# A change to a kernel

A Trainium2 kernel in Tile. Each change is traced through the code before it is run; then its result is given, and at the end why.

## The inputs

From the reference program:

~~~python
D_MODEL = 1024
BATCH = 1
SEQ = 512
DEPTH = 2
HEAD_DIM = 64
ROPE_THETA = 10000.0
NORM_EPS = 1e-6
PLE_DIM = 256
BLOCK = 128
A_HEADS = 8
IDX_HEADS = 8
IDX_DIM = 64
TOPK_MAX = 256
B_HEADS = 8
B_KV_HEADS = 2
B_WINDOW = 128
C_HEADS = 8
C_PATTERNS = ((128, 1), (512, 4), (2048, 16))
D_HEADS = 4
D_QK_DIM = 64
D_V_DIM = 128
A_WIDTH = A_HEADS * HEAD_DIM
B_WIDTH = B_HEADS * HEAD_DIM
C_WIDTH = C_HEADS * HEAD_DIM
D_WIDTH = D_HEADS * D_V_DIM
EVEN_SPLITS = (A_WIDTH, HEAD_DIM, HEAD_DIM, IDX_HEADS * IDX_DIM, IDX_DIM, IDX_HEADS, A_WIDTH,
               B_WIDTH, B_KV_HEADS * HEAD_DIM, B_KV_HEADS * HEAD_DIM, B_WIDTH)
ODD_SPLITS = (C_WIDTH, C_WIDTH, C_WIDTH, C_WIDTH,
              D_HEADS * 2 * D_QK_DIM, D_HEADS * 2 * D_QK_DIM, D_WIDTH, D_WIDTH)
kernel_name = 'hybrid_dsa_swa_dilated_diff_trunk'
~~~

The reference program's inputs, by name, type and shape:

~~~text
x: float32 [1, 512, 1024]
p: float32 [2, 1, 512, 256]
norm_gain: float32 [2, 1024]
w_in_even: float32 [1, 1024, 3016]
w_out_even: float32 [1, 1024, 1024]
a_q_gain: float32 [1, 64]
a_k_gain: float32 [1, 64]
idx_k_gain: float32 [1, 64]
b_q_gain: float32 [1, 64]
b_k_gain: float32 [1, 64]
b_sinks: float32 [1, 8]
w_in_odd: float32 [1, 1024, 4096]
w_out_odd: float32 [1, 1024, 1024]
c_q_gain: float32 [1, 64]
c_k_gain: float32 [1, 64]
d_q_gain: float32 [1, 64]
d_k_gain: float32 [1, 64]
d_lambda_q1: float32 [1, 64]
d_lambda_k1: float32 [1, 64]
d_lambda_q2: float32 [1, 64]
d_lambda_k2: float32 [1, 64]
d_subln_gain: float32 [1, 128]
ple_norm_gain: float32 [2, 1024]
w_ple_gate: float32 [2, 1024, 1024]
w_ple_proj: float32 [2, 256, 1024]
~~~

## The kernel

This version passes the check below. Lines that stand in the diff are not repeated here, as marked.

~~~python
import math
from contextlib import ExitStack
import numpy as np
import concourse.bass as bass
import concourse.tile as tile
from concourse import mybir
from concourse._compat import with_exitstack
F32 = mybir.dt.float32
F32R = mybir.dt.float32r
AF = mybir.ActivationFunctionType
ALU = mybir.AluOpType
AX = mybir.AxisListType
P = 128
T = 512
NT = T // P
D = 1024
NK = D // P
HD = 64
# ... lines 19 to 24 stand in the diff
EVEN = dict(aq=0, ak=512, av=576, iq=640, ik=1152, iw=1216, ag=1224, bq=1736, bk=2248, bv=2376, bg=2504)
ODD = dict(cq=0, ck=512, cv=1024, cg=1536, dq=2048, dk=2560, dv=3072, dg=3584)
@with_exitstack
def tile_trunk(ctx: ExitStack, tc: tile.TileContext, a: dict, out: bass.AP):
    nc = tc.nc
    PSUM = bass.MemoryType.PSUM
    const = ctx.enter_context(tc.tile_pool(name="const", bufs=1))
    sb = ctx.enter_context(tc.tile_pool(name="sb", bufs=2))
    ps = ctx.enter_context(tc.tile_pool(name="ps", bufs=1, space=PSUM))
    cnt = [0]
# ... lines 35 to 42 stand in the diff
        return ps.tile([P, 512], F32, name=uid("ob"), tag="ob", bufs=1)
    def slot(shape, dt=F32):
        return sb.tile(shape, dt, name=uid("slot"), tag="slot", bufs=5)
    def tmp(shape=(P, 512), tag="t", bufs=4, dt=F32):
        return sb.tile(list(shape), dt, name=uid(tag), tag=tag, bufs=bufs)
    def tiny(n, tag="tiny", bufs=8):
        return sb.tile([P, n], F32, name=uid(tag), tag=f"{tag}{n}", bufs=bufs)
    X = const.tile([P, NT, D], F32, name="X")
    xsrc = a["x"][0].rearrange("(t p) d -> p t d", p=P)
# ... lines 52 to 58 stand in the diff
    ident = const.tile([P, P], F32, name="ident")
    nc.sync.dma_start(out=ident, in_=a["c_ident"])
    cs = const.tile([P, NT, HD], F32, name="cs")
    nc.sync.dma_start(out=cs, in_=a["c_cos"].rearrange("(t p) d -> p t d", p=P))
    sn = const.tile([P, NT, HD], F32, name="sn")
    nc.sync.dma_start(out=sn, in_=a["c_sin"].rearrange("(t p) d -> p t d", p=P))
    mcausal = const.tile([P, T], F32, name="mcausal")
    nc.sync.dma_start(out=mcausal, in_=a["c_causal"])
    mhalf = const.tile([P, 8], F32, name="mhalf")
    nc.vector.memset(mhalf, -0.5)
    AT = const.tile([P, 2, NK, T], F32R, name="AT")
    Y = const.tile([P, NK, T], F32, name="Y")
    def hilo(hi, lo, src):
# ... lines 72 to 77 stand in the diff
            raw = sb.tile([P, 512], F32, name=uid("raw"), tag="raw", bufs=4)
            o = 0
            for src, w in parts:
                nc.sync.dma_start(out=raw[:, o:o + w], in_=src[kt * P:(kt + 1) * P, :])
                o += w
            w2 = sb.tile([P, 2, 512], F32R, name=uid("w2"), tag="w2", bufs=8)
# ... lines 84 to 89 stand in the diff
        act = AT if act is None else act
        banks = {}
        last = len(pieces) - 1
        def mms(t, i):
            kt, w2 = pieces[i]
            for c, (xa, wa) in enumerate(PASSES):
                nc.tensor.matmul(banks[t][:, :n], act[:, xa, kt, t * P:(t + 1) * P], w2[:, wa, :n],
                                 start=(i == 0 and c == 0), stop=(i == last and c == 2))
        if order == "kt":
            for t in tiles:
                banks[t] = mm_bank()
            for i in range(last + 1):
                for t in tiles:
                    mms(t, i)
            for t in tiles:
                evac(t, banks[t])
        else:
            for t in tiles:
                banks[t] = mm_bank()
# ... lines 109 to 115 stand in the diff
        for i, (kt, w2) in enumerate(pieces):
            for m in range(4):
# ... lines 118 to 128 stand in the diff
        rs = tiny(n)
        nc.gpsimd.tensor_tensor(out=rs, in0=e, in1=mhalf[:, :n], op=ALU.pow)
        return rs
    def norm_tile(t, g):
        h = sb.tile([P, D], F32, name=uid("h"), tag="h", bufs=1)
        ss = tiny(1)
        nc.scalar.activation(out=h, in_=X[:, t, :], func=AF.Square, scale=1.0 / 32.0, accum_out=ss)
        rs = rs_pow(ss, 1, EPS)
# ... lines 137 to 143 stand in the diff
            hs = slice(half * 4, half * 4 + 4)
            bv = b.rearrange("p (k n) -> p k n", k=4)
            hilo(AT[:, 0, hs, t * P:(t + 1) * P], AT[:, 1, hs, t * P:(t + 1) * P], bv)
    def rope_gain(src, qscale, name_bufs="tab"):
        tab = sb.tile([P, 2, NT, HD], F32, name=uid("tab"), tag="tab", bufs=4)
        g = sb.tile([P, 2, HD], F32, name=uid("gq"), tag="gq", bufs=2)
        nc.sync.dma_start(out=g[:, 0, :], in_=src.partition_broadcast(P))
        nc.sync.dma_start(out=g[:, 1, 0:32], in_=src[32:64].partition_broadcast(P))
        nc.sync.dma_start(out=g[:, 1, 32:64], in_=src[0:32].partition_broadcast(P))
        rope_table(tab[:, 0], tab[:, 1], g, qscale)
        return tab
    def rope_table(tc_, ts_, g, qscale):
        for tab, base, i in ((tc_, cs, 0), (ts_, sn, 1)):
            nc.vector.scalar_tensor_tensor(
                out=tab, in0=base, scalar=qscale,
                in1=g[:, i, :].unsqueeze(1).to_broadcast([P, NT, HD]), op0=ALU.mult, op1=ALU.mult)
    def rope(raw, nh, tabc, tabs, normed):
        if normed:
            sq = tmp()
            nc.scalar.activation(out=sq[:, :nh * HD], in_=raw, func=AF.Square)
            ss = tiny(nh)
            nc.vector.tensor_reduce(out=ss, in_=sq[:, :nh * HD].rearrange("p (h d) -> p h d", h=nh),
                                    axis=AX.X, op=ALU.add)
            rs = rs_pow(ss, nh, HD * EPS)
        else:
            rs = None
        t1 = tmp()
        t2 = tmp()
        nc.vector.tensor_tensor(out=t1[:, :nh * HD].rearrange("p (h d) -> p h d", h=nh),
                                in0=raw.rearrange("p (h d) -> p h d", h=nh), in1=tabc, op=ALU.mult)
        nc.vector.tensor_tensor(out=t2[:, :nh * HD].rearrange("p (h s d) -> p h s d", h=nh, s=2),
                                in0=raw.rearrange("p (h s d) -> p h s d", h=nh, s=2)[:, :, ::-1, :],
                                in1=tabs.rearrange("p h (s d) -> p h s d", s=2), op=ALU.mult)
        nc.vector.tensor_tensor(out=t1[:, :nh * HD], in0=t1[:, :nh * HD], in1=t2[:, :nh * HD], op=ALU.add)
        return t1, rs
    def head_evac(dst, tab, normed=True):
        def evac(t, bank):
            raw = tmp(tag="raww", bufs=2)
            nc.scalar.copy(out=raw, in_=bank)
            bc = [P, 8, HD]
            y, rs = rope(raw, 8, tab[0][:, t, :].unsqueeze(1).to_broadcast(bc),
                         tab[1][:, t, :].unsqueeze(1).to_broadcast(bc), normed)
            if normed:
# ... lines 187 to 211 stand in the diff
                mine = []
                for kb in range(nkb):
                    nc.tensor.transpose(b[:, o:o + P], prs[j][:, kb * P:(kb + 1) * P], ident)
                    mine.append(pt[:, o:o + P])
                    o += P
# ... lines 217 to 296 stand in the diff
                th = tmp()
                nc.scalar.activation(out=th, in_=bank, func=AF.Tanh, scale=0.5)
                nc.vector.scalar_tensor_tensor(out=th, in0=th, scalar=1.0, in1=pws[c][:, t, :],
                                               op0=ALU.add, op1=ALU.mult)
                xs = X[:, t, c * 512:(c + 1) * 512]
                nc.vector.scalar_tensor_tensor(out=xs, in0=th, scalar=0.5, in1=xs, op0=ALU.mult, op1=ALU.add)
# ... lines 303 to 309 stand in the diff
        norm_tile(t, gain)
    we = a["w_in_even"][0]
    def ecols(k):
        return cols(we, EVEN[k])
    iqT = slot([P, 4, T])
# ... lines 315 to 321 stand in the diff
        src = a[gname][0]
        nc.sync.dma_start(out=g[:, 0, :], in_=src.partition_broadcast(P))
        nc.sync.dma_start(out=g[:, 1, 0:32], in_=src[32:64].partition_broadcast(P))
        nc.sync.dma_start(out=g[:, 1, 32:64], in_=src[0:32].partition_broadcast(P))
        rope_table(ktab[:, 0, :, i, :], ktab[:, 1, :, i, :], g, sc)
    kTe = slot([P, 4, T])
    Ve = const.tile([P, NT, 200], F32, name="Ve")
    def small_evac(t, bank):
        raw = tmp(tag="raww", bufs=2)
        nc.scalar.copy(out=raw[:, :256], in_=bank[:, :256])
        nc.scalar.copy(out=Ve[:, t, :], in_=bank[:, 256:456])
        y, rs = rope(raw[:, :256], 4, ktab[:, 0, t], ktab[:, 1, t], True)
        z = tmp()
# ... lines 335 to 351 stand in the diff
            rel = tmp()
            nc.scalar.activation(out=rel[:, :n], in_=b[:, :n], func=AF.Relu)
            w = Ve[:, qb, 192 + h:193 + h]
            if h == 0:
                nc.vector.scalar_tensor_tensor(out=acc[:, :n], in0=rel[:, :n], scalar=w, in1=causal(qb),
                                               op0=ALU.mult, op1=ALU.subtract)
            else:
                nc.vector.scalar_tensor_tensor(out=acc[:, :n], in0=rel[:, :n], scalar=w, in1=acc[:, :n],
                                               op0=ALU.mult, op1=ALU.add)
        return acc
    def select(qb, acc):
        n = (qb + 1) * P
        for _ in range(TOPK // 8):
            m8 = tiny(8, tag="m8", bufs=2)
            nc.vector.max(out=m8, in_=acc[:, :n])
            nc.vector.match_replace(out=acc[:, :n], in_to_replace=m8, in_values=acc[:, :n], imm_value=GONE)
        nc.vector.tensor_scalar(out=acc[:, :n], in0=acc[:, :n], scalar1=0.5 * GONE, scalar2=BIG,
                                op0=ALU.is_gt, op1=ALU.mult)
        return acc
    tab_bq = rope_gain(a["b_q_gain"][0], -1.0)
    tab_aq = rope_gain(a["a_q_gain"][0], -1.0)
    mwin = sb.tile([P, T], F32, name="mwin", tag="mk2", bufs=1)
    nc.sync.dma_start(out=mwin[:, :256], in_=a["c_window"])
# ... lines 375 to 421 stand in the diff
    def ocols(k):
        return cols(wd, ODD[k])
    tab_ck = rope_gain(a["c_k_gain"][0], 8.0)
    tab_cq = rope_gain(a["c_q_gain"][0], -1.0)
    tab_dk = rope_gain(a["d_k_gain"][0], 8.0)
    tab_dq = rope_gain(a["d_q_gain"][0], -1.0)
    mdil = sb.tile([P, T], F32, name="mdil", tag="mk2", bufs=1)
    nc.sync.dma_start(out=mdil, in_=a["c_dilated"])
    lq = tmp((P, 4, HD))
    for i, k in enumerate(("d_lambda_q1", "d_lambda_k1", "d_lambda_q2", "d_lambda_k2")):
        nc.sync.dma_start(out=lq[:, i, :], in_=a[k][0].partition_broadcast(P))
    lqv = lq.rearrange("p (u v) d -> p u v d", u=2)
    nc.vector.tensor_tensor(out=lqv[:, :, 0, :], in0=lqv[:, :, 0, :], in1=lqv[:, :, 1, :], op=ALU.mult)
    ld = const.tile([P, 2], F32, name="ld")
    nc.vector.tensor_reduce(out=ld, in_=lqv[:, :, 0, :], axis=AX.X, op=ALU.add)
    nc.scalar.activation(out=ld, in_=ld, func=AF.Exp)
    neglam = const.tile([P, 1], F32, name="neglam")
    nc.vector.tensor_tensor(out=neglam, in0=ld[:, 1:2], in1=ld[:, 0:1], op=ALU.subtract)
# ... lines 440 to 446 stand in the diff
        return evac
    ckT = slot([P, 4, T])
# ... lines 449 to 457 stand in the diff
    def attend_d(qb):
# ... lines 459 to 511 stand in the diff
    dkT = slot([P, 4, T])
    proj_tok(wdk, head_evac(dkT, (tab_dk[:, 0], tab_dk[:, 1])))
    wdv = weights(ocols("dv"), range(NK))
# ... lines 515 to 558 stand in the diff
    ang = np.arange(T, dtype=np.float32)[:, None] * inv[None, :].astype(np.float32)
    cos, sin = np.cos(ang).astype(np.float32), np.sin(ang).astype(np.float32)
    p = np.arange(P)[:, None]
    c = np.arange(T)[None, :]
    delta = 3 * P + p - c
    causal = np.where(delta >= 0, 0.0, BIG).astype(np.float32)
    mult = (delta <= 128).astype(np.int64) + (delta % 4 == 0) + (delta % 16 == 0)
    ok = (delta >= 0) & (mult > 0)
    dilated = np.where(ok, -np.log(np.maximum(mult, 1)), BIG).astype(np.float32)
    dist = p + P - np.arange(2 * P)[None, :]
    window = np.where((dist >= 0) & (dist < 128), 0.0, BIG).astype(np.float32)
    return {
        "c_ident": np.eye(P, dtype=np.float32),
        "c_cos": np.ascontiguousarray(np.concatenate([cos, cos], axis=1)),
        "c_sin": np.ascontiguousarray(np.concatenate([-sin, sin], axis=1)),
        "c_causal": causal,
        "c_dilated": dilated,
        "c_window": window,
    }
def kernel(**inputs):
    import concourse.bacc as bacc
    from concourse.bass_utils import run_bass_kernel_spmd
    nc = bacc.Bacc("TRN2", target_bir_lowering=False, num_devices=1)
    host = {k: np.ascontiguousarray(v) for k, v in inputs.items()}
    host.update(_constants())
    arrays, aps = {}, {}
    for name, arr in host.items():
        arrays[f"in_{name}_dram"] = arr
        aps[name] = nc.dram_tensor(f"in_{name}_dram", arr.shape, mybir.dt.from_np(arr.dtype), kind="ExternalInput").ap()
    out = nc.dram_tensor("out_0_dram", (1, T, D), F32, kind="ExternalOutput").ap()
    with tile.TileContext(nc) as tc:
        tile_trunk(tc, aps, out)
    r = run_bass_kernel_spmd(nc, [arrays], core_ids=[0])
    return r.results[0]["out_0_dram"]
~~~

## The check

Each version is built for the chip and then run in the instruction-level simulator with its race detector on. The run must end, and the outputs must be finite and agree with the reference within bounds. A version can fail by a data race, a semaphore race, a deadlock, NaN or inf, wrong values, a read of memory that it has not written, or a refusal by the build. The simulator fills memory that was never written with NaN and refuses most reads of bytes that still belong to an earlier tile. Tile gives a tile its slot at its first write; tiles of one tag take their slots in the order in which the code first writes them, while other ready work may be reordered; a deadlock over slots is found when the kernel is built.

## Change 1, to the kernel above

~~~diff
--- before.py
+++ after.py
@@ -19,6 +19,7 @@
 EPS = 1e-6
 BIG = 1.0e30
 GONE = -3.0e38
+BOOST = 300
 TOPK = 128
 IDX_SCALE = 512.0 ** -0.5
 LAMBDA_INIT = 0.8 - 0.6 * math.exp(-0.3)
@@ -35,8 +36,10 @@
     def uid(s):
         cnt[0] += 1
         return f"{s}{cnt[0]}"
-    def st_bank():
-        return ps.tile([P, 512], F32, name=uid("st"), tag="st", bufs=3)
+    def s_bank():
+        return ps.tile([P, 512], F32, name=uid("sk"), tag="sk", bufs=2)
+    def t_bank():
+        return ps.tile([P, 512], F32, name=uid("tk"), tag="tk", bufs=1)
     def mm_bank():
         return ps.tile([P, 512], F32, name=uid("mm"), tag="mm", bufs=4)
     def o_bank():
@@ -52,7 +55,7 @@
     for t in range(NT):
         nc.sync.dma_start(out=X[:, t, :], in_=xsrc[:, t, :])
     def gain_tile(src):
-        g = sb.tile([P, D], F32, name=uid("gain"), tag="gain", bufs=2)
+        g = sb.tile([P, D], F32, name=uid("gain"), tag="gain", bufs=1)
         nc.sync.dma_start(out=g, in_=src.partition_broadcast(P))
         return g
     gain = gain_tile(a["norm_gain"][0])
@@ -72,6 +75,9 @@
         nc.scalar.copy(out=hi, in_=src)
         nc.vector.tensor_tensor(out=lo, in0=src, in1=hi.bitcast(F32), op=ALU.subtract)
     def weights(parts, kts):
+        with tc.high_priority(offset=BOOST):
+            return weights_(parts, kts)
+    def weights_(parts, kts):
         pieces = []
         n = sum(w for _, w in parts)
         for kt in kts:
@@ -84,6 +90,7 @@
             hilo(w2[:, 0, :n], w2[:, 1, :n], raw[:, :n])
             pieces.append((kt, w2))
         return pieces, n
+    gated = {}
     PASSES = ((0, 0), (0, 1), (1, 0))
     def proj_tok(pieces_n, evac, tiles=range(NT), order="kt", act=None):
         pieces, n = pieces_n
@@ -109,7 +116,7 @@
                 for i in range(last + 1):
                     mms(t, i)
                 evac(t, banks[t])
-    def proj_gate(pieces_n, y0):
+    def proj_gate(pieces_n, y0, done):
         pieces, n = pieces_n
         banks = [mm_bank() for _ in range(4)]
         last = len(pieces) - 1
@@ -118,11 +125,20 @@
                 for c, (xa, wa) in enumerate(PASSES):
                     nc.tensor.matmul(banks[m], w2[:, wa, m * P:(m + 1) * P], AT[:, xa, kt, :],
                                      start=(i == 0 and c == 0), stop=(i == last and c == 2))
+        d = done * P
         for m in range(4):
+            y = Y[:, y0 + m, :]
             th = tmp()
             nc.scalar.activation(out=th, in_=banks[m], func=AF.Tanh, scale=0.5)
-            nc.vector.scalar_tensor_tensor(out=Y[:, y0 + m, :], in0=th, scalar=1.0, in1=banks[m],
-                                           op0=ALU.add, op1=ALU.mult)
+            if done:
+                nc.vector.scalar_tensor_tensor(out=th[:, :d], in0=th[:, :d], scalar=1.0, in1=banks[m][:, :d],
+                                               op0=ALU.add, op1=ALU.mult)
+            if done < NT:
+                nc.vector.scalar_tensor_tensor(out=y[:, d:], in0=th[:, d:], scalar=1.0, in1=banks[m][:, d:],
+                                               op0=ALU.add, op1=ALU.mult)
+            if done:
+                nc.vector.tensor_tensor(out=y[:, :d], in0=y[:, :d], in1=th[:, :d], op=ALU.mult)
+        gated[y0] = True
     def rs_pow(ss, n, eps):
         e = tiny(n)
         nc.gpsimd.tensor_scalar(out=e, in0=ss, scalar1=1.0, scalar2=eps, op0=ALU.mult, op1=ALU.add)
@@ -137,7 +153,7 @@
         nc.vector.scalar_tensor_tensor(out=h, in0=X[:, t, :], scalar=rs[:, 0:1], in1=g,
                                        op0=ALU.mult, op1=ALU.mult)
         for half in range(2):
-            b = st_bank()
+            b = t_bank()
             for i in range(4):
                 kt = half * 4 + i
                 nc.tensor.transpose(b[:, i * P:(i + 1) * P], h[:, kt * P:(kt + 1) * P], ident)
@@ -187,25 +203,23 @@
                 nc.vector.tensor_tensor(out=y.rearrange("p (h d) -> p h d", h=8),
                                         in0=y.rearrange("p (h d) -> p h d", h=8),
                                         in1=rs.unsqueeze(2).to_broadcast(bc), op=ALU.mult)
-            b = st_bank()
+            b = t_bank()
             for i in range(4):
                 nc.tensor.transpose(b[:, i * P:(i + 1) * P], y[:, i * P:(i + 1) * P], ident)
             nc.scalar.copy(out=dst[:, :, t * P:(t + 1) * P], in_=b.rearrange("p (k n) -> p k n", k=4))
         return evac
-    def exp_rows(bank, o, n, mask, init):
-        pr = sb.tile([P, 512], F32, name=uid("pr"), tag="pr", bufs=4)
-        nm = tiny(1, tag="nm")
+    def exp_rows(bank, o, n, mask, init, nm, den):
+        pr = sb.tile([P, 512], F32, name=uid("pr"), tag="pr", bufs=6)
         nc.vector.tensor_tensor_reduce(out=pr[:, :n], in0=bank[:, o:o + n], in1=mask, scale=1.0,
                                        scalar=init, op0=ALU.add, op1=ALU.min, accum_out=nm)
-        den = tiny(1, tag="den")
-        nc.scalar.activation(out=pr[:, :n], in_=pr[:, :n], func=AF.Exp, scale=-1.0, bias=nm[:, 0:1],
+        nc.scalar.activation(out=pr[:, :n], in_=pr[:, :n], func=AF.Exp, scale=-1.0, bias=nm,
                              accum_out=den)
-        return pr, nm, den
+        return pr
     def probs_t(prs, nkb):
         outs = []
         groups = [[0, 1]] if nkb * len(prs) <= 4 and len(prs) == 2 else [[j] for j in range(len(prs))]
         for grp in groups:
-            b = st_bank()
+            b = t_bank()
             o = 0
             pt = sb.tile([P, 512], F32, name=uid("pt"), tag="pt", bufs=2)
             for j in grp:
@@ -217,80 +231,85 @@
                 outs.append(mine)
             nc.scalar.copy(out=pt[:, :o], in_=b[:, :o])
         return outs
+    def scores(qT, kT, p, qb, key0, n, hk):
+        outs = []
+        for j in range(2):
+            bank = s_bank()
+            off = 0
+            rows = slice(64 * j, 64 * j + 64)
+            nc.tensor.matmul(bank[:, off:off + n], qT[rows, p, qb * P:(qb + 1) * P],
+                             kT(hk + j)[rows, key0 * P:key0 * P + n], start=True, stop=True)
+            outs.append((bank, off))
+        return outs
     def attend(qb, key0, qT, kT, V, mask, y0, sink=None):
         nkb = qb + 1 - key0
         n = nkb * P
         ob = o_bank()
         for p in range(4):
             prs = []
+            nm = tiny(2, tag="nm")
+            den = tiny(2, tag="den")
+            for j, (bank, off) in enumerate(scores(qT, kT, p, qb, key0, n, 2 * p)):
+                h = 2 * p + j
+                init = 3.0e38 if sink is None else sink[0][:, h:h + 1]
+                prs.append(exp_rows(bank, off, n, mask[:, :n], init, nm[:, j:j + 1], den[:, j:j + 1]))
+            if sink is not None:
+                es = tiny(2, tag="es")
+                nc.vector.tensor_tensor(out=es, in0=nm, in1=sink[1][:, 2 * p:2 * p + 2], op=ALU.add)
+                nc.scalar.activation(out=es, in_=es, func=AF.Exp)
+                nc.vector.tensor_tensor(out=den, in0=den, in1=es, op=ALU.add)
+            r = tiny(2, tag="r")
+            nc.vector.reciprocal(out=r, in_=den)
             for j in range(2):
-                h = 2 * p + j
-                if j == 0 or n > 256:
-                    sbk = st_bank()
-                    off = 0
-                else:
-                    off = n
-                rows = slice(64 * j, 64 * j + 64)
-                nc.tensor.matmul(sbk[:, off:off + n], qT[rows, p, qb * P:(qb + 1) * P],
-                                 kT(h)[rows, key0 * P:(qb + 1) * P], start=True, stop=True)
-                init = 3.0e38 if sink is None else sink[0][:, h:h + 1]
-                pr, nm, den = exp_rows(sbk, off, n, mask[:, :n], init)
-                if sink is not None:
-                    es = tiny(1, tag="es")
-                    nc.scalar.activation(out=es, in_=nm, func=AF.Exp, bias=sink[1][:, h:h + 1], scale=1.0)
-                    nc.vector.tensor_tensor(out=den, in0=den, in1=es, op=ALU.add)
-                r = tiny(1, tag="r")
-                nc.vector.reciprocal(out=r, in_=den)
-                nc.vector.tensor_scalar(out=pr[:, :n], in0=pr[:, :n], scalar1=r[:, 0:1], scalar2=None,
+                nc.vector.tensor_scalar(out=prs[j][:, :n], in0=prs[j][:, :n], scalar1=r[:, j:j + 1], scalar2=None,
                                         op0=ALU.mult)
-                prs.append(pr)
             pts = probs_t(prs, nkb)
             for kb in range(nkb):
                 for j in range(2):
                     nc.tensor.matmul(ob[64 * j:64 * j + 64, p * P:(p + 1) * P], V(2 * p + j, key0 + kb),
                                      pts[j][kb], start=(kb == 0), stop=(kb == nkb - 1))
+        put_y(y0, qb, ob, 0.5)
+    def put_y(y0, qb, bank, scale):
         ys = Y[:, y0:y0 + 4, qb * P:(qb + 1) * P]
-        nc.vector.scalar_tensor_tensor(out=ys, in0=ob.rearrange("p (k n) -> p k n", k=4), scalar=0.5, in1=ys,
-                                       op0=ALU.mult, op1=ALU.mult)
-    def split_y(y0, t):
-        ts_ = slice(t * P, (t + 1) * P)
-        hilo(AT[:, 0, y0:y0 + 4, ts_], AT[:, 1, y0:y0 + 4, ts_], Y[:, y0:y0 + 4, ts_])
+        bv = bank.rearrange("p (k n) -> p k n", k=4)
+        if gated.get(y0):
+            nc.vector.scalar_tensor_tensor(out=ys, in0=bv, scalar=scale, in1=ys, op0=ALU.mult, op1=ALU.mult)
+        else:
+            nc.scalar.activation(out=ys, in_=bv, func=AF.Copy, scale=scale)
+    def split_y(m):
+        hilo(AT[:, 0, m, :], AT[:, 1, m, :], Y[:, m, :])
     def add_x(col):
         def evac(t, bank):
             nc.vector.tensor_tensor(out=X[:, t, col:col + 512], in0=X[:, t, col:col + 512], in1=bank, op=ALU.add)
         return evac
-    def ple_proj(layer):
+    def ple_pT(layer):
         pT = slot([P, 2, 2, T], F32R)
         for t in range(NT):
             pt_ = tmp()
             nc.sync.dma_start(out=pt_[:, :256], in_=a["p"][layer, 0, t * P:(t + 1) * P, :])
-            b = st_bank()
+            b = t_bank()
             for i in range(2):
                 nc.tensor.transpose(b[:, i * P:(i + 1) * P], pt_[:, i * P:(i + 1) * P], ident)
             bv = b[:, :256].rearrange("p (k n) -> p k n", k=2)
             hilo(pT[:, 0, :, t * P:(t + 1) * P], pT[:, 1, :, t * P:(t + 1) * P], bv)
-        pws = []
-        for c in range(2):
-            pw = slot([P, NT, 512])
-            wp = weights([(a["w_ple_proj"][layer][:, c * 512:(c + 1) * 512], 512)], range(2))
-            def evac(t, bank, pw=pw):
-                nc.scalar.copy(out=pw[:, t, :], in_=bank)
-            proj_tok(wp, evac, act=pT)
-            pws.append(pw)
-        return pws
+        return pT
+    def ple_half(layer, pT, c):
+        pw = slot([P, NT, 512])
+        wp = weights([(a["w_ple_proj"][layer][:, c * 512:(c + 1) * 512], 512)], range(2))
+        def evac(t, bank):
+            nc.scalar.copy(out=pw[:, t, :], in_=bank)
+        proj_tok(wp, evac, act=pT)
+        return pw
     def cols(w, o, n=512):
         return [(w[:, o:o + n], n)]
-    def finish_layer(layer, wout, pws, next_gain, last):
-        pg = gain_tile(a["ple_norm_gain"][layer])
+    def out_half(wout, y0, order):
         for c in range(2):
-            w = weights(cols(wout, c * 512), range(4))
+            w = weights(cols(wout, c * 512), range(y0, y0 + 4))
             if c == 0:
-                for t in range(NT):
-                    split_y(0, t)
-            proj_tok(w, add_x(c * 512), order="kt" if c == 0 else "tok")
-        for t in range(NT):
-            norm_tile(t, pg)
-        ng = None if last else gain_tile(next_gain)
+                for m in range(y0, y0 + 4):
+                    split_y(m)
+            proj_tok(w, add_x(c * 512), order="kt" if c == 0 else order)
+    def ple(layer, pws, last):
         for c in range(2):
             w = weights(cols(a["w_ple_gate"][layer], c * 512), range(NK))
             def evac(t, bank, c=c):
@@ -303,7 +322,6 @@
                 if last:
                     nc.sync.dma_start(out=out[0, t * P:(t + 1) * P, c * 512:(c + 1) * 512], in_=xs)
             proj_tok(w, evac, order="tok")
-        return ng
     def causal(qb):
         return mcausal[:, (3 - qb) * P:]
     for t in range(NT):
@@ -315,7 +333,7 @@
     proj_tok(weights(ecols("iq"), range(NK)), head_evac(iqT, (cs, sn), normed=False), order="tok")
     wsmall = weights([(we[:, EVEN[k]:EVEN[k] + n], n) for k, n in
                       (("ak", 64), ("ik", 64), ("bk", 128), ("av", 64), ("bv", 128), ("iw", 8))], range(NK))
-    ktab = slot([P, 2, NT, 4, HD])
+    ktab = Y[:, 0:4, :].rearrange("p a (b h d) -> p (a b) h d", b=2, h=4).rearrange("p (u t) h d -> p u t h d", u=2)
     for i, (gname, sc) in enumerate((("a_k_gain", 8.0), ("idx_k_gain", 8.0 * IDX_SCALE), ("b_k_gain", 8.0),
                                      ("b_k_gain", 8.0))):
         g = sb.tile([P, 2, HD], F32, name=uid("gq"), tag="gq", bufs=2)
@@ -335,17 +353,16 @@
         nc.vector.tensor_tensor(out=z.rearrange("p (h u d) -> p h u d", h=4, u=2),
                                 in0=y[:, :256].rearrange("p (h d) -> p h d", h=4).unsqueeze(2).to_broadcast([P, 4, 2, HD]),
                                 in1=rs.unsqueeze(2).unsqueeze(3).to_broadcast([P, 4, 2, HD]), op=ALU.mult)
-        b = st_bank()
+        b = t_bank()
         for i in range(4):
             nc.tensor.transpose(b[:, i * P:(i + 1) * P], z[:, i * P:(i + 1) * P], ident)
         nc.scalar.copy(out=kTe[:, :, t * P:(t + 1) * P], in_=b.rearrange("p (k n) -> p k n", k=4))
     proj_tok(wsmall, small_evac, order="kt")
-    masksA = {}
     def index(qb):
         n = (qb + 1) * P
         acc = sb.tile([P, 512], F32, name=uid("acc"), tag="acc", bufs=3)
         for h in range(8):
-            b = st_bank()
+            b = t_bank()
             rows = slice(64 * (h % 2), 64 * (h % 2) + 64)
             nc.tensor.matmul(b[:, :n], iqT[rows, h // 2, qb * P:(qb + 1) * P], kTe[rows, 1, :n],
                              start=True, stop=True)
@@ -375,47 +392,42 @@
     sink = const.tile([P, 2, 8], F32, name="sink")
     nc.sync.dma_start(out=sink[:, 1, :], in_=a["b_sinks"][0].partition_broadcast(P))
     nc.vector.tensor_scalar(out=sink[:, 0, :], in0=sink[:, 1, :], scalar1=-1.0, scalar2=None, op0=ALU.mult)
-    wbq = weights(ecols("bq"), range(NK))
-    bqT = slot([P, 4, T])
-    proj_tok(wbq, head_evac(bqT, (tab_bq[:, 0], tab_bq[:, 1])))
-    masksA[0] = causal(0)
-    acc = index(1)
-    masksA[1] = select(1, acc)
-    proj_gate(weights(ecols("bg"), range(NK)), 4)
-    aqT = slot([P, 4, T])
-    waq = weights(ecols("aq"), range(NK))
     def attend_b(qb):
         k0 = max(0, qb - 1)
         attend(qb, k0, bqT, lambda h: kTe[:, 2 + h // 4, :], lambda h, kb: Ve[:, kb, 64 + 64 * (h // 4):128 + 64 * (h // 4)],
                mwin[:, 0:256] if qb else mwin[:, 128:256], 4, sink=(sink[:, 0, :], sink[:, 1, :]))
     def attend_a(qb, mask):
         attend(qb, 0, aqT, lambda h: kTe[:, 0, :], lambda h, kb: Ve[:, kb, 0:64], mask, 0)
+    wbq = weights(ecols("bq"), range(NK))
+    mA = [causal(0)] + [select(qb, index(qb)) for qb in (1, 2, 3)]
+    bqT = slot([P, 4, T])
+    proj_tok(wbq, head_evac(bqT, (tab_bq[:, 0], tab_bq[:, 1])))
+    waq = weights(ecols("aq"), range(NK))
     attend_b(0)
     attend_b(1)
+    aqT = slot([P, 4, T])
     proj_tok(waq, head_evac(aqT, (tab_aq[:, 0], tab_aq[:, 1])))
-    wag = weights(ecols("ag"), range(NK))
-    acc = index(2)
-    m2 = select(2, acc)
+    wbg = weights(ecols("bg"), range(NK))
     attend_b(2)
     attend_b(3)
-    proj_gate(wag, 0)
-    attend_a(0, masksA[0])
-    attend_a(1, masksA[1])
-    acc = index(3)
-    m3 = select(3, acc)
-    attend_a(2, m2[:, :384])
-    def first_half(wout):
-        for c in range(2):
-            w = weights(cols(wout, c * 512), range(4, 8))
-            if c == 0:
-                for t in range(NT):
-                    split_y(4, t)
-            proj_tok(w, add_x(c * 512))
+    attend_a(0, mA[0])
+    attend_a(1, mA[1])
+    proj_gate(wbg, 4, 4)
+    wag = weights(ecols("ag"), range(NK))
+    attend_a(2, mA[2])
+    proj_gate(wag, 0, 3)
     wo = a["w_out_even"][0]
-    first_half(wo)
-    attend_a(3, m3[:, :512])
-    pws = ple_proj(0)
-    gain = finish_layer(0, wo, pws, a["norm_gain"][1], False)
+    attend_a(3, mA[3])
+    out_half(wo, 4, "kt")
+    pT = ple_pT(0)
+    pw0 = ple_half(0, pT, 0)
+    pw1 = ple_half(0, pT, 1)
+    pg = gain_tile(a["ple_norm_gain"][0])
+    out_half(wo, 0, "tok")
+    for t in range(NT):
+        norm_tile(t, pg)
+    gain = gain_tile(a["norm_gain"][1])
+    ple(0, (pw0, pw1), False)
     for t in range(NT):
         norm_tile(t, gain)
     wd = a["w_in_odd"][0]
@@ -440,7 +452,7 @@
     nc.vector.tensor_scalar(out=neglam, in0=neglam, scalar1=-LAMBDA_INIT, scalar2=None, op0=ALU.add)
     subg = const.tile([P, 1], F32, name="subg")
     nc.sync.dma_start(out=subg, in_=a["d_subln_gain"][0].rearrange("(p o) -> p o", o=1))
-    nc.vector.tensor_scalar(out=subg, in0=subg, scalar1=0.5 * (1.0 - LAMBDA_INIT), scalar2=None, op0=ALU.mult)
+    nc.vector.tensor_scalar(out=subg, in0=subg, scalar1=0.5 * (1.0 - LAMBDA_INIT) * 128.0 ** 0.5, scalar2=None, op0=ALU.mult)
     def v_evac(dst):
         def evac(t, bank):
             nc.scalar.copy(out=dst[:, t, :], in_=bank)
@@ -449,9 +461,6 @@
     proj_tok(weights(ocols("ck"), range(NK)), head_evac(ckT, (tab_ck[:, 0], tab_ck[:, 1])), order="tok")
     cV = slot([P, NT, 512])
     proj_tok(weights(ocols("cv"), range(NK)), v_evac(cV))
-    cqT = slot([P, 4, T])
-    proj_tok(weights(ocols("cq"), range(NK)), head_evac(cqT, (tab_cq[:, 0], tab_cq[:, 1])))
-    proj_gate(weights(ocols("cg"), range(NK)), 0)
     def attend_c(qb):
         attend(qb, 0, cqT, lambda h: ckT[:, h // 2, :], lambda h, kb: cV[:, kb, h * HD:(h + 1) * HD],
                mdil[:, (3 - qb) * P:], 0)
@@ -459,53 +468,39 @@
         nkb = qb + 1
         n = nkb * P
         ob = o_bank()
-        dens = []
+        rr = tiny(8, tag="rr", bufs=3)
         for h in range(4):
-            prs = []
-            den = tiny(2, tag="dd")
-            for c in range(2):
-                if c == 0 or n > 256:
-                    sbk = st_bank()
-                    off = 0
-                else:
-                    off = n
-                rows = slice(64 * c, 64 * c + 64)
-                nc.tensor.matmul(sbk[:, off:off + n], dqT[rows, h, qb * P:(qb + 1) * P], dkT[rows, h, :n],
-                                 start=True, stop=True)
-                pr, nm, dn = exp_rows(sbk, off, n, causal(qb), 3.0e38)
-                prs.append((pr, dn))
-            (p1, d1), (p2, d2) = prs
-            r = tiny(2, tag="rr")
-            nc.vector.reciprocal(out=r[:, 0:1], in_=d1)
-            nc.vector.reciprocal(out=r[:, 1:2], in_=d2)
+            nm = tiny(2, tag="nm")
+            den = tiny(2, tag="den")
+            p1, p2 = [exp_rows(bank, off, n, causal(qb)[:, :n], 3.0e38, nm[:, j:j + 1], den[:, j:j + 1])
+                      for j, (bank, off) in enumerate(scores(dqT, lambda x: dkT[:, x // 2, :], h, qb, 0, n, 2 * h))]
+            nc.vector.reciprocal(out=rr[:, 2 * h:2 * h + 2], in_=den)
             kap = tiny(1, tag="kap")
-            nc.vector.scalar_tensor_tensor(out=kap, in0=d1, scalar=neglam[:, 0:1], in1=r[:, 1:2],
-                                           op0=ALU.mult, op1=ALU.mult)
+            nc.vector.scalar_tensor_tensor(out=kap, in0=den[:, 0:1], scalar=neglam[:, 0:1],
+                                           in1=rr[:, 2 * h + 1:2 * h + 2], op0=ALU.mult, op1=ALU.mult)
             nc.vector.scalar_tensor_tensor(out=p1[:, :n], in0=p2[:, :n], scalar=kap[:, 0:1], in1=p1[:, :n],
                                            op0=ALU.mult, op1=ALU.add)
-            dens.append(r)
             pts = probs_t([p1], nkb)[0]
             for kb in range(nkb):
                 nc.tensor.matmul(ob[:, h * P:(h + 1) * P], pts[kb], dV[:, kb, h * P:(h + 1) * P],
                                  start=(kb == 0), stop=(kb == nkb - 1))
+        ss = tiny(4, tag="ss4")
         od = tmp()
         for h in range(4):
-            nc.scalar.activation(out=od[:, h * P:(h + 1) * P], in_=ob[:, h * P:(h + 1) * P], func=AF.Copy,
-                                 scale=dens[h][:, 0:1])
-        ss = tiny(4, tag="ss4")
-        sq = tmp()
-        for h in range(4):
-            nc.scalar.activation(out=sq[:, h * P:(h + 1) * P], in_=od[:, h * P:(h + 1) * P], func=AF.Square,
-                                 scale=128.0 ** -0.5, accum_out=ss[:, h:h + 1])
-        rs = rs_pow(ss, 4, EPS)
-        nc.vector.tensor_tensor(out=od.rearrange("p (h d) -> p h d", h=4), in0=od.rearrange("p (h d) -> p h d", h=4),
+            nc.scalar.activation(out=od[:, h * P:(h + 1) * P], in_=ob[:, h * P:(h + 1) * P], func=AF.Square,
+                                 scale=rr[:, 2 * h:2 * h + 1], accum_out=ss[:, h:h + 1])
+        rs = rs_pow(ss, 4, 128 * EPS)
+        nc.vector.tensor_tensor(out=rs, in0=rs, in1=rr.rearrange("p (h c) -> p h c", c=2)[:, :, 0], op=ALU.mult)
+        nc.vector.tensor_tensor(out=od.rearrange("p (h d) -> p h d", h=4), in0=ob.rearrange("p (h d) -> p h d", h=4),
                                 in1=rs.unsqueeze(2).to_broadcast([P, 4, P]), op=ALU.mult)
-        b = st_bank()
+        b = t_bank()
         for h in range(4):
             nc.tensor.transpose(b[:, h * P:(h + 1) * P], od[:, h * P:(h + 1) * P], ident)
-        ys = Y[:, 4:8, qb * P:(qb + 1) * P]
-        nc.vector.scalar_tensor_tensor(out=ys, in0=b.rearrange("p (k n) -> p k n", k=4), scalar=subg[:, 0:1], in1=ys,
-                                       op0=ALU.mult, op1=ALU.mult)
+        put_y(4, qb, b, subg[:, 0:1])
+    wcq = weights(ocols("cq"), range(NK))
+    gated.clear()
+    cqT = slot([P, 4, T])
+    proj_tok(wcq, head_evac(cqT, (tab_cq[:, 0], tab_cq[:, 1])))
     wdk = weights(ocols("dk"), range(NK))
     attend_c(0)
     attend_c(1)
@@ -515,44 +510,27 @@
     attend_c(2)
     dV = slot([P, NT, 512])
     proj_tok(wdv, v_evac(dV))
-    wdg = weights(ocols("dg"), range(NK))
+    wcg = weights(ocols("cg"), range(NK))
     attend_c(3)
-    proj_gate(wdg, 4)
+    proj_gate(wcg, 0, 4)
     dqT = slot([P, 4, T])
     proj_tok(weights(ocols("dq"), range(NK)), head_evac(dqT, (tab_dq[:, 0], tab_dq[:, 1])))
+    wdg = weights(ocols("dg"), range(NK))
     wo = a["w_out_odd"][0]
     attend_d(0)
     attend_d(1)
-    def c_half():
-        for c in range(2):
-            w = weights(cols(wo, c * 512), range(4))
-            if c == 0:
-                for t in range(NT):
-                    split_y(0, t)
-            proj_tok(w, add_x(c * 512))
-    c_half()
     attend_d(2)
+    proj_gate(wdg, 4, 3)
     attend_d(3)
-    pws = ple_proj(1)
+    out_half(wo, 0, "kt")
+    pT = ple_pT(1)
+    pw0 = ple_half(1, pT, 0)
+    pw1 = ple_half(1, pT, 1)
     pg = gain_tile(a["ple_norm_gain"][1])
-    for c in range(2):
-        w = weights(cols(wo, c * 512), range(4, 8))
-        if c == 0:
-            for t in range(NT):
-                split_y(4, t)
-        proj_tok(w, add_x(c * 512), order="kt" if c == 0 else "tok")
+    out_half(wo, 4, "tok")
     for t in range(NT):
         norm_tile(t, pg)
-    for c in range(2):
-        w = weights(cols(a["w_ple_gate"][1], c * 512), range(NK))
-        def evac(t, bank, c=c):
-            th = tmp()
-            nc.scalar.activation(out=th, in_=bank, func=AF.Tanh, scale=0.5)
-            nc.vector.scalar_tensor_tensor(out=th, in0=th, scalar=1.0, in1=pws[c][:, t, :], op0=ALU.add, op1=ALU.mult)
-            xs = X[:, t, c * 512:(c + 1) * 512]
-            nc.vector.scalar_tensor_tensor(out=xs, in0=th, scalar=0.5, in1=xs, op0=ALU.mult, op1=ALU.add)
-            nc.sync.dma_start(out=out[0, t * P:(t + 1) * P, c * 512:(c + 1) * 512], in_=xs)
-        proj_tok(w, evac, order="tok")
+    ple(1, (pw0, pw1), True)
 def _constants():
     half = HD // 2
     inv = np.float32(10000.0) ** (-np.arange(half, dtype=np.float32) / np.float32(half))
~~~

### Trace

1. The hunks, in the diff's order.
 - `BOOST = 300`: a constant for `weights`.
 - PSUM tag `st` (3 banks) becomes `sk` (2) and `tk` (1).
 - Tag `gain` goes from 2 slots to 1.
 - `weights` wraps `weights_` in `tc.high_priority(offset=BOOST)`; the dict `gated` is new.
 - `proj_gate(…, done)`: splits columns at `d = done * P` over `th`, `banks[m]` and `Y`.
 - `norm_tile`, `head_evac`, `probs_t`, `small_evac`, `index`: now use `t_bank`.
 - `exp_rows`: takes `nm` and `den` from its caller; `pr` goes from 4 to 6 slots.
 - `scores`, `attend`, `put_y`, `split_y(m)`, `ple_pT`, `ple_half`, `out_half`, `ple`: new or rewritten.
 - `ktab` moves from a slot into `Y[:, 0:4, :]`.
 - Even schedule: all masks in `mA`, gates after attention.
 - Odd schedule: `subg` gains `128.0 ** 0.5`, `attend_d` is rewritten, gates come late.

2. PSUM and SBUF space. The banks are sk 2 + tk 1 + mm 4 + ob 1 = 8, each [P, 512] fp32 = 2 KiB, which is all the Trainium skill's PSUM page gives. In SBUF, `pr` adds 2 × 2048 = 4096 B and `gain` drops 1 × 4096 B.
 The large tiles after the change are const X 16384, AT 32768, Y 16384, Ve 3200, masks and tables 4608, and pool sb 136192 (slot 40960, w2 32768, pr 12288, raw, t and tab 8192 each, acc 6144, gain, h, raww and pt 4096 each, mk2 2048, gq 1024). That is 209536 B of about 212,800, leaving about 3,300 for small tiles.
 At 32 B apiece, the 8-deep tiny tags fall from 11 (`tiny1/4/8`, `nm1`, `den1`, `es1`, `r1`, `dd2`, `rr2`, `kap1`, `ss44`) to 9. Adding `rr8` (3) and `m88` (2) gives 2304 + 96 + 64 = 2464 B, and small const tiles add about 200. It fits, and the net change from the earlier version is negative.

3. Slots of tag `slot`, 5 deep, in first-write order: iqT 1, kTe 2, bqT 3, aqT 4, pT 5, pw0 6, pw1 7, ckT 8, cV 9, cqT 10, dkT 11, dV 12, dqT 13, pT 14, pw0 15, pw1 16. Does any tile need the slot of one still to be read later in the code?
 - pw0 (6) needs one free slot, iqT's, last read in `index(3)`; pw1 (7) needs a second, bqT's, done at `attend_b(3)`. Both reads are earlier.
 - ckT, cV and cqT need three more: kTe's and aqT's, last read in `attend_a(3, mA[3])`, and pT's, done in `ple_half`.
 - dkT and dV need pw0 and pw1, done in `ple(0, …)`.
 - dqT needs ckT, and `attend_c(3)` precedes `dqT = slot(...)`.
 - The last three need cV, cqT and dkT, the last of which is read until `attend_d(3)`, before `ple_half(1, pT, 1)`.
 No cycle.

4. Could the boosted weights hold a slot against earlier code? `w2` has 8 slots and a full projection takes 8. wbq is consumed before waq is made, waq before wbg, wbg before wag; wcq, wdk, wdv, wcg, the dq weights and wdg follow the same way. `out_half` takes 4 per c. From the ninth on, each `w2` waits for matmuls written earlier in the code, and `raw` waits only for `hilo`. Priority does not change the first-write order within a tag. That `tc.high_priority` accepts `offset` is not shown by any printed line; that stays open.

5. The single `tk` bank. In `probs_t` with nkb = 4 the groups are [0] and [1]; each makes its bank, transposes 4 blocks, then runs `nc.scalar.copy(out=pt[:, :o], in_=b[:, :o])` before the next `b = t_bank()`. Both `pt` tiles stay live, and there are 2. `norm_tile`, `small_evac`, `ple_pT`, `index` and `attend_d` each read their bank before asking for another. `scores` takes exactly 2 `sk` banks, both drained by `exp_rows` before the next p. `pr`: 2 live of 6. `acc`: exactly 3 tiles, one per `qb in (1, 2, 3)`. No cycle.

6. `gain` with one slot: `pg` is written after the first-layer norms; `gain = gain_tile(a["norm_gain"][1])` comes after the `norm_tile(t, pg)` loop; the odd `pg` comes after the `norm_tile(t, gain)` loop. Each reader precedes the next writer in code.

7. Is `ktab` in Y well formed? `Y[:, 0:4, :]` has 4 × 512 elements; b=2, h=4, d=64 split 512. Axes a (stride 512) and b (stride 256) merge to 8 rows of 256, then u=2, t=4. `rope_table` writes `ktab[:, 0, :, i, :]`, [P, 4, 64], for i = 0..3, so all of it is written before `small_evac` reads `ktab[:, 0, t]`. The first overwrite is `put_y(0, 0, …)` in `attend_a(0, mA[0])`, later in code and a tracked write-after-read.

8. `scores` and masks. With p=3, j=1: rows 64..127 of `qT[rows, 3, …]` and `kT(7)[rows, key0*P:key0*P+n]`, the same keys as `(qb+1)*P`. For `attend_d`, `dkT[:, (2h+j)//2, :]` is head h. Masks: `causal(0)` has 128 columns for n=128; `mA[2][:, :384]`; `mwin[:, 128:256][:, :128]` for qb=0. Widths match.

9. Softmax values. `nm` columns 0 and 1 come from two reductions; `es = exp(nm + sink)` is the former exp with bias, and the reciprocal covers both columns. Each column of `den` is written by `accum_out` before the pair is read; these are cross-engine accesses that Tile tracks. `bias=nm` is now a [P, 1] slice.

10. Does the gate multiply everything once? Even, y0=4: `attend_b` 0..3 take the `AF.Copy, scale=0.5` branch because `gated.get(4)` is None. `proj_gate(wbg, 4, 4)` has d=512: `th = (th+1)*bank`, then `y *= th`; the `done < NT` branch is skipped. y0=0: blocks 0..2 are copied; `proj_gate(wag, 0, 3)` multiplies columns 0..383 and writes 384..511; `attend_a(3)` finds `gated[0]` and multiplies.
 Odd: would stale flags survive? `gated.clear()` runs before `attend_c(0)`. C blocks 0..3 are copied, then gated with done 4; D blocks 0..2, then done 3, then block 3 multiplied. Every Y byte read in place was written by an earlier `put_y`.

11. Operand legality. The new DVE instructions in `proj_gate` take one PSUM input (`banks[m]`) and one SBUF, or two SBUF inputs, all from partition 0, so the two-PSUM warning of the Trainium skill's PSUM page and the quadrant hold of its VectorE page are not met. For D blocks 0..2, `put_y` with `subg[:, 0:1]` is an ACTIVATE with a [P, 1] scale, which its ScalarE page allows.

12. `attend_d` arithmetic. Formerly: od = ob·r1, ms = Σod²/128, od·(ms+EPS)^-0.5. Now: ss = Σ(ob·r1)², rs = (ss + 128·EPS)^-0.5 = (128(ms+EPS))^-0.5, then rs·r1 multiplies ob. The missing sqrt(128) is in `subg`. `rr` viewed as (h c) at c=0 gives r1 for each h. `rr[:, 2h+1]` is 1/d2 in `kap`. Equal. `od` serves first as a discarded Square output, then DVE overwrites it, tracked on one tile.

13. AT reuse. `out_half(wo, 4, "kt")` overwrites AT chunks 4..7 after `proj_gate(wag, …)`, the last even projection. Odd: `out_half(wo, 0, …)` follows `proj_gate(wdg, …)`. `split_y(m)` reads full Y rows: even row 4..7 finished at wbg, 0..3 at `attend_a(3)`; odd 0..3 at wcg, 4..7 at `attend_d(3)`. Weight rows `range(y0, y0+4)` match AT chunks. Norm reads X after both halves.

14. Names: `aqT`, `bqT`, `cqT`, `dqT` are bound before the first call that closes over them. `finish_layer`, `ple_proj`, `masksA` and `st_bank` have no caller left, and all three-argument `proj_gate` calls are present. `ple` takes `last` and stores only for layer 1.

15. Weighing: no fault was found. The riskiest new access is the deferred gate's in-place read of Y, closed by the full set of `put_y` calls before each `proj_gate` and by `gated.clear()`. The residual doubt is the unseen `high_priority` interface and the scheduling it causes. The forecast is a pass.

Verdict before the run: it passes the check (chance of passing: 88 in 100).

### Result

The version passed the check.

## Why change 1 passed

A near version failed with a data race:

~~~text
PsumBankConflict: PSUM bank conflict (core 0): PE WRITE(sk299_1227) and the earlier PE WRITE(sk299_1227) both use PSUM bank 6, partitions 0-31, and nothing orders them: the earlier instruction is PE instruction #436 and engine PE is only synchronized with PE instructions through #431. PSUM collision: two Tensor Engine matmuls from different row tiles (stationary operands at SBUF partitions 0 and 64, tiling mode 64x128) write the same PSUM bank quadrant (partitions 0-127 and 0-127) without ordering. The PE array runs different row tiles of one tiling mode concurrently; on trn2 this is NRT error 1004 (PSUM_COLLISION) at 4 or more fp32 columns per matmul and silently wrong sums at 1-2 columns.
[cut]
~~~

From that version to this one:

~~~diff
--- before.py
+++ after.py
@@ -235,9 +235,6 @@
         outs = []
         for j in range(2):
-            if j == 0 or n > 256:
-                bank = s_bank()
-                off = 0
-            else:
-                off = n
+            bank = s_bank()
+            off = 0
             rows = slice(64 * j, 64 * j + 64)
             nc.tensor.matmul(bank[:, off:off + n], qT[rows, p, qb * P:(qb + 1) * P],
~~~

The easiest place to break is the pair of matmuls in `scores`. For j = 0 and j = 1 the operands start at SBUF partitions 0 and 64 (`rows = slice(64 * j, 64 * j + 64)`), so they are different row tiles, and both are issued before any `exp_rows` reads. Per the Trainium skill's PSUM page, different row tiles may not write one bank at the same time, and software must order them.

`bank = s_bank()` inside the loop gives each j its own bank. With `bufs=2`, a bank returns only after the VectorE reduction in `exp_rows` has read it, and that read waits for its matmul.

The near version took a bank only when `j == 0 or n > 256` and otherwise wrote at `off = n`. For n of 128 or 256 both row tiles hit one `sk` bank with nothing between them. Its message says this: partitions 0 and 64, one bank, PE synchronized only through #431 before #436. Disjoint columns do not help. Which `attend` or `attend_d` call it was is not printed.

The kernel before the change shared a bank too, but there `exp_rows` stood between the two matmuls. The second write likely waited on that VectorE access of the same bank (no run isolates this).

On a chip. No chip run of this version is shown, and a pass in the simulator leaves that open.

The trace in hindsight. The forecast was right. One sentence is too wide: step 10 ends with "Every Y byte read in place was written by an earlier `put_y`", but the gated `put_y` of block 3 in `attend_a(3, mA[3])` and `attend_d(3)` reads in place what `proj_gate` wrote. Those bytes are still written first, so the verdict does not change. The deciding fact is only brushed in step 5, "`scores` takes exactly 2 `sk` banks, both drained by `exp_rows` before the next p", which counts slots for a cycle and never asks which row tiles share a bank; step 8 names rows 64..127 only to check indices. So the real hazard closed by a bank count made for another purpose. Recounted: 8 banks, 209536 B and 2464 B of tiny tiles all hold. Step 4 left `high_priority(offset=...)` open; the pass settles that it builds.

To carry over. When score matmuls for two heads at SBUF partitions 0 and 64 are moved next to each other, check whether they still share a PSUM bank: an intervening read may have been the only order between the row tiles.
